# A change to a kernel

A Trainium2 kernel in raw Bass for eight cores. Each change is traced through the code before it is run; then its result is given, and at the end why.

## The inputs

From the reference program:

~~~python
D_MODEL = 2048
BATCH = 1
SEQ = 512
DEPTH = 1
D_MIX = D_MODEL
D_ATTN = D_MIX // 2
D_CONV = D_MIX - D_ATTN
ATTN_HEAD_DIM = 64
ATTN_VALUE_DIM = 2 * ATTN_HEAD_DIM
N_ATTN_HEADS = D_ATTN // ATTN_VALUE_DIM
QK_COLS = N_ATTN_HEADS * 2 * ATTN_HEAD_DIM
V_COLS = N_ATTN_HEADS * ATTN_VALUE_DIM
GLU_COLS = 2 * D_CONV
D_IN_PROJ = 2 * QK_COLS + V_COLS + GLU_COLS
CONV_WIDTH = 31
QUERY_BLOCK = 128
REL_BUCKETS = 32
REL_MAX_EXACT = REL_BUCKETS // 2
REL_MAX_DISTANCE = 128
PEER_HEADS = 8
PEER_N_KEYS = 128
PEER_N_EXPERTS = PEER_N_KEYS * PEER_N_KEYS
PEER_KEY_DIM = 256
PEER_HALF_DIM = PEER_KEY_DIM // 2
PEER_TOPK = 16
PEER_TOKEN_BLOCK = 128
LN_EPS = 1e-5
DEEPNORM_ALPHA = (2.0 * DEPTH) ** 0.25
DEEPNORM_BETA = (8.0 * DEPTH) ** -0.25
kernel_name = "hybrid_diffattn_conformer_peer_deepnorm"
_drawn_inputs = setup_inputs
def setup_inputs(seed: int = 0) -> dict:
    key = jax.random.key(seed)
    ks = jax.random.split(key, 24)
    f32 = jnp.float32
    nrm = lambda k, shape: jax.random.normal(k, shape, f32)
    L = DEPTH
    return {
        "x": nrm(ks[0], (BATCH, SEQ, D_MODEL)),
        "w_in": nrm(ks[1], (L, D_MODEL, D_IN_PROJ)) * D_MODEL ** -0.5,
        "b_glu": 0.02 * nrm(ks[2], (L, GLU_COLS)),
        "conv_w": nrm(ks[3], (L, CONV_WIDTH, D_CONV)) * CONV_WIDTH ** -0.5,
        "conv_b": 0.02 * nrm(ks[4], (L, D_CONV)),
        "conv_ln_g": 1.0 + 0.02 * nrm(ks[5], (L, D_CONV)),
        "conv_ln_b": 0.02 * nrm(ks[6], (L, D_CONV)),
        "lambda_q1": 0.1 * nrm(ks[7], (L, ATTN_HEAD_DIM)),
        "lambda_k1": 0.1 * nrm(ks[8], (L, ATTN_HEAD_DIM)),
        "lambda_q2": 0.1 * nrm(ks[9], (L, ATTN_HEAD_DIM)),
        "lambda_k2": 0.1 * nrm(ks[10], (L, ATTN_HEAD_DIM)),
        "subln_g": 1.0 + 0.02 * nrm(ks[11], (L, ATTN_VALUE_DIM)),
        "rel_bias": 0.1 * nrm(ks[12], (REL_BUCKETS, N_ATTN_HEADS)),
        "w_out": nrm(ks[13], (L, D_MIX, D_MODEL)) * (D_MIX ** -0.5) * DEEPNORM_BETA,
        "ln1_g": 1.0 + 0.02 * nrm(ks[14], (L, D_MODEL)),
        "ln1_b": 0.02 * nrm(ks[15], (L, D_MODEL)),
        "peer_wq": nrm(ks[16], (L, D_MODEL, PEER_HEADS * PEER_KEY_DIM)) * D_MODEL ** -0.5,
        "peer_keys": nrm(ks[17], (L, PEER_HEADS, 2, PEER_N_KEYS, PEER_HALF_DIM)) * PEER_HALF_DIM ** -0.5,
        "peer_u": nrm(ks[18], (L, PEER_N_EXPERTS, D_MODEL)) * D_MODEL ** -0.5,
        "peer_v": nrm(ks[19], (L, PEER_N_EXPERTS, D_MODEL)) * DEEPNORM_BETA,
        "ln2_g": 1.0 + 0.02 * nrm(ks[20], (L, D_MODEL)),
        "ln2_b": 0.02 * nrm(ks[21], (L, D_MODEL)),
    }
def setup_inputs(seed=0):
    import zlib
    import numpy as np
    out = dict(_drawn_inputs(seed))
    spreads = {}
    factors = {'b_glu': 2.91,
     'conv_ln_g': 2.832,
     'conv_ln_b': 3.117,
     'lambda_q2': 3.453,
     'lambda_k2': 5.172,
     'ln2_g': 8.247,
     'ln2_b': 7.945,
     'lambda_q1': 3.561,
     'lambda_k1': 4.627,
     'subln_g': 2.932}
    for name, (base, spread) in spreads.items():
        noise = np.random.default_rng([zlib.crc32(name.encode()), seed]).standard_normal(out[name].shape)
        drawn = base * np.exp(spread * noise) if base else spread * noise
        out[name] = __import__('jax').numpy.asarray(drawn.astype(out[name].dtype))
    for name, factor in factors.items():
        out[name] = (out[name] * factor).astype(out[name].dtype)
    return out
~~~

## The kernel

This version passes the check below. Parts that the changes do not touch are left out, as marked.

~~~python
import math
from contextlib import ExitStack
import numpy as np
import concourse.bass as bass
from concourse import mybir
from concourse.alu_op_type import AluOpType as ALU
F32 = mybir.dt.float32
F32R = mybir.dt.float32r
U32 = mybir.dt.uint32
ACT = mybir.ActivationFunctionType
AX_X = mybir.AxisListType.X
CORES = 8
P = 128
T = 512
OWN = T // CORES
D = 2048
KT = D // P
CB = 512
HEADS = 8
DH = 64
DC = 1024
CT = DC // P
TAPS = 31
HALO = TAPS - 1
CONV_T = HALO + OWN
CH_PAR = TAPS + 5
BUCKETS = 32
MAX_EXACT = BUCKETS // 2
MAX_DISTANCE = 128
PH = 8
NK = 128
TOPK = 16
EPS = 1e-5
ALPHA = 2.0 ** 0.25
LAMBDA_INIT = 0.8 - 0.6 * math.exp(-0.3 * 0)
MASKED = -1.0e30
TAKEN = -3.0e38
QK_COLS = HEADS * 2 * DH
V_COL0 = 2 * QK_COLS
GLU_COL0 = V_COL0 + HEADS * 2 * DH
BV = OWN - 1 + T
LN_DVE = 3
LK, UK = 4, 2
RAW_SLOTS = 6
HI_SLOTS = 6
KEY_SLOTS = 4
SLOT_BYTES = LK * 512 * 4
ROOMS = RAW_SLOTS + KEY_SLOTS + 4
BLOCK_UNITS = KT // UK
LOADS = ("KGGGGG" * 2 + "KGGGGGG" + "K" + "Q" * 8 + "KKKK" + "OOOO" + "XOXOXX"
         + "V" * 8 + "OO" + "A" * 8 + "W" * 16)
UNITS = len(LOADS) * LK // UK
def at(kind, n):
    return 2 * [l for l, k in enumerate(LOADS) if k == kind][n // 2] + n % 2
def unit(u):
    return LOADS[u // 2], 2 * LOADS[:u // 2].count(LOADS[u // 2]) + u % 2
U_WQ = at("W", 0)
WIDE = [u for u in range(UNITS) if unit(u)[0] in "GKX"]
def wide_before(u):
    return sum(w < u for w in WIDE)
PRODUCTS = ((0, 0), (0, 1), (1, 0))
K_BANKS = (0, 1, 2, 3)
GLU_BANKS = (4, 5, 4, 5)
GLU_T_BANKS = (6, 7)
Q_BANKS = (4, 5)
QT_BANKS = (6, 4)
CONV_BANK, LOGIT_BANK, TURN_BANK = 4, 6, 7
PX_BANKS = (0, 1)
PV_BANKS = (6, 7, 0, 1)
AT_BANK = 6
ACC = (5, 4, 3, 2)
X1_BANKS = (6, 7, 0, 1)
QP_BANKS = (0, 1)
SC_BANKS = (6, 7)
TAIL = 96
REST = T - TAIL
PARTS = ((0, 2), (2, 4), (4, 8), (8, 12), (12, 16))
PART_AT = {("K", 0): 0, ("K", 1): 1, ("G", 2): 2, ("G", 4): 3, ("G", 6): 4, ("K", 2): 2, ("K", 4): 3, ("K", 6): 4}
SLOTS = 4 * TOPK
SPREADS = 8
ROUTE_AFTER = {1: 8, 2: 14, 3: 22}
GATES_LATER = 3
FIRST_ROWS = 4
FIRST_LATE = U_WQ + 12
# ... lines 85 to 97 left out
FREE_AT = ([-1] * RAW_SLOTS + [at("K", KT - 1)] * KEY_SLOTS
           + [at("O", 0), at("O", 3), at("O", 7), at("V", KT - 1)])
def load_slots():
    free = list(FREE_AT)
    slots = []
    for l in range(UNITS // 2):
        slots.append(min(range(ROOMS), key=lambda s: free[s]))
        free[slots[-1]] = 2 * l + 1
    before = [max((k for k in range(l) if slots[k] == slots[l]), default=None) for l in range(len(slots))]
    return slots, before
# ... lines 108 to 115 left out
    def __init__(self, eng, sem):
        self.eng, self.sem, self.total = eng, sem, 0
    def __call__(self, ins):
        self.total += 1
        return ins.then_inc(self.sem, 1)
    def wait(self, behind=0):
        if self.total > behind:
            self.eng.wait_ge(self.sem, self.total - behind)
def layer(nc, x_tailT, x_restT, x_loads, x_own, par, lam_rows, weights, rel_bias_t,
          gb_first, keys_t, peer_u, peer_v, gb_second, out):
    bias_rows = nc.dram_tensor("bias_rows", [HEADS, BV], F32, kind="Internal")
    BASE, END = 16512, 229344
    top = [BASE]
    def place(name, shape, dt, at=None):
        size = (int(np.prod(shape[1:])) * 4 + 31) // 32 * 32
        if at is None:
            at = top[0]
            top[0] += size
        assert at + size <= END, (name, at + size - END)
        return nc.alloc_sbuf_tensor_at(name, shape, dt, offset=at), at, at + size
    def fixed(name, shape, dt):
        return place(name, shape, dt)[0]
    actT, ACTT = place("actT", [P, KT, 2, T], F32R)[:2]
    RAW = place("rows", [P, RAW_SLOTS, LK, CB], F32)[1]
    hi, HI, HI_END = place("hi", [P, HI_SLOTS, UK, CB], F32R)
# ... lines 141 to 147 left out
    PR_END = top[0]
    ex, EX, EX_END = place("ex", [P, 2, T], F32)
    bias_t, BIAS, BIAS_END = place("bias_t", [P, 2, T], F32)
    qblk, QBLK = place("qblk", [P, HEADS, 2 * OWN], F32)[:2]
    x_tail, X_TAIL = place("x_tail", [P, KT, TAIL], F32)[:2]
    mixT = place("mixT", [P, KT, OWN], F32, X_TAIL)[0]
    x1T = place("x1T", [P, KT, OWN], F32, HI + 2 * 2 * D * 2)[0]
    conv_in, CONV_IN, _ = place("conv_in", [P, CT, CONV_T], F32)
# ... lines 156 to 163 left out
    alpha_id = fixed("alpha_id", [OWN, P], F32)
    ones = fixed("ones", [P, P], F32)
    pair_sum = fixed("pair_sum", [P, OWN], F32)
    jmat = fixed("jmat", [P, 2, OWN], F32)
    iota_top = fixed("iota_top", [P, TOPK], F32)
    conv_mu, e_ = place("conv_mu", [P, OWN], F32, MISC + CB * 4)[0::2]
    conv_std, e_ = place("conv_std", [P, OWN], F32, e_)[0::2]
# ... lines 171 to 176 left out
    ln_stats = fixed("ln_stats", [OWN, 4, 6], F32)
    ln_mv = fixed("ln_mv", [OWN, 2], F32)
    ln_rstd = fixed("ln_rstd", [OWN, 1], F32)
    ln_shift = fixed("ln_shift", [OWN, 1], F32)
    x_rest, e_ = place("x_rest", [P, KT, REST], F32, KT_AT)[0::2]
    assert e_ <= PT_END
    rel_t, e_ = place("rel_t", [HEADS, BUCKETS], F32, EX)[0::2]
    bv, e_ = place("bv", [HEADS, BV], F32, e_)[0::2]
    lam_in, e_ = place("lam_in", [P, 4, DH], F32, e_)[0::2]
    lam_pr, e_ = place("lam_pr", [P, 2, DH], F32, e_)[0::2]
    lam_s, e_ = place("lam_s", [P, 2], F32, e_)[0::2]
    neg_lam, e_ = place("neg_lam", [P, 1], F32, e_)[0::2]
# ... lines 189 to 195 left out
    x1, e_ = place("x1", [P, D], F32, KT_AT + SLOT_BYTES)[0::2]
    assert e_ <= PT
    keysT, LATER = place("keysT", [P, 2 * PH, NK], F32, PX + SLOT_BYTES)[0::2]
    gb1 = place("gb1", [OWN, 2, D], F32, PT)[0]
# ... lines 200 to 202 left out
    qpT, e_ = place("qpT", [P, 2, 4, OWN], F32, LATER)[0::2]
    sc2, e_ = place("sc2", [P, 2, NK], F32, e_)[0::2]
    cand, e_ = place("cand", [P, 1, TOPK * TOPK], F32, e_)[0::2]
    cand2, e_ = place("cand2", [P, 1, TOPK * TOPK], F32, e_)[0::2]
    spread, e_ = place("spread", [P, SPREADS, OWN], F32, e_)[0::2]
    assert e_ <= LOW_END
    sq_junk = place("sq_junk", [P, HEADS // 2, P], F32, LOW_END)[0]
    qs2, e_ = place("qs2", [P, 2, CB], F32, LOW_END)[0::2]
    top_v, e_ = place("top_v", [P, 2, TOPK], F32, e_)[0::2]
    top_i, e_ = place("top_i", [P, 2, TOPK], U32, e_)[0::2]
    top_f, e_ = place("top_f", [P, 2, TOPK], F32, e_)[0::2]
    best_v, e_ = place("best_v", [P, 1, TOPK], F32, e_)[0::2]
    best_c, e_ = place("best_c", [P, 1, TOPK], U32, e_)[0::2]
    pick_u, e_ = place("pick_u", [P, 2, TOPK], U32, e_)[0::2]
    pick_f, e_ = place("pick_f", [P, 2, TOPK], F32, e_)[0::2]
    ij, e_ = place("ij", [P, 2, TOPK], F32, e_)[0::2]
    name_f, e_ = place("name_f", [P, TOPK], F32, e_)[0::2]
    gate, e_ = place("gate", [P, SLOTS], F32, e_)[0::2]
    gsum, e_ = place("gsum", [P, 2], F32, e_)[0::2]
    idx, e_ = place("idx", [P, SLOTS], U32, e_)[0::2]
    dots, e_ = place("dots", [P, SLOTS], F32, e_)[0::2]
    gelu, e_ = place("gelu", [P, SLOTS], F32, e_)[0::2]
    assert e_ <= PX_END
    gb2, e_ = place("gb2", [OWN, 2, D], F32, HI)[0::2]
    assert e_ <= HI_END
    slot_of, load_before = load_slots()
    ring = sorted(range(ROOMS), key=lambda s: max(l for l in range(UNITS // 2) if slot_of[l] == s))
    u_slots, v_slots = ring[0:1] + ring[2:5], ring[1:2] + ring[5:]
    def row_buffer(s):
        return raw[s][:, :, :].rearrange("p j c -> p (j c)")
    ctx = ExitStack()
    with ctx:
        psum = ctx.enter_context(nc.psum_tensor("psum", [P, 8, CB], F32))
        def sem(name):
            return ctx.enter_context(nc.semaphore(name))
# ... lines 238 to 260 left out
        at_rec, map_w, p_ps, p_hi, p_lo = sem("at_rec"), sem("map_w"), sem("p_ps"), sem("p_hi"), sem("p_lo")
# ... lines 262 to 264 left out
        own_in, gb1_in, gb2_in, keys_in = sem("own_in"), sem("gb1_in"), sem("gb2_in"), sem("keys_in")
        low_ok, res_step, ln_stat = sem("low_ok"), sem("res_step"), sem("ln_stat")
        ln_mvs, ln_std, ln_r, ln_c, ln_y, ln_z, ln_zg, ln_yp = (sem(n) for n in (
            "ln_mvs", "ln_std", "ln_r", "ln_c", "ln_y", "ln_z", "ln_zg", "ln_yp"))
# ... lines 269 to 272 left out
        v_in = [sem(f"v_in{s}") for s in range(len(v_slots))]
        dot_ok, gelu_ok, spread_ok, v_used = (sem(n) for n in ("dot_ok", "gelu_ok", "spread_ok", "v_used"))
        alpha_ok, sum_ok, y_out = sem("alpha_ok"), sem("sum_ok"), sem("y_out")
        PARAMS = 3 * 16
        def wait_low(eng, u):
            eng.wait_ge(unit_lo, wide_before(u) + 1)
        def wait_normed(eng, which, c):
            if c < LN_DVE:
                eng.wait_ge(ln_y, which * LN_DVE + c + 1)
            else:
                eng.wait_ge(ln_yp, which + 1)
        def unit_rows(u, slots):
            l, k0 = u * UK // LK, u * UK % LK
            return slots[slot_of[l]][:, k0:k0 + UK, :]
        def unit_raw(u):
            return unit_rows(u, raw)
        def unit_low(u):
            return unit_rows(u, raw_low)
        block = ctx.enter_context(nc.Block())
        @block.sync
        def _(sp):
            def source(l):
                if LOADS[l] == "X":
                    return x_loads[LOADS[:l].count("X")]
                return weights[l - LOADS[:l].count("X")]
            def load(l):
                s = slot_of[l]
                if load_before[l] is not None:
                    sp.wait_ge(unit_used, 2 * load_before[l] + 2)
                elif homes[s] == MISC:
                    sp.wait_ge(cl_mul, 1)
                elif homes[s] == EX:
                    sp.wait_ge(p_ps, HEADS)
                elif s >= RAW_SLOTS:
                    sp.wait_ge(unit_used, FREE_AT[s] + 1)
                sp.dma_start(row_buffer(s), source(l)).then_inc(raw_in[s], 16)
            def load_x(i, dst, src, arrived):
                k0, k1 = PARTS[i]
                sp.dma_start(dst[:, k0:k1, :], src[:, k0:k1, :]).then_inc(arrived[i], 16)
            def load_window(u):
                window_parts(u, lambda i: load_x(i, x_tail, x_tailT, tail_in),
                             lambda i: load_x(i, x_rest, x_restT, rest_in))
            for n in range(2):
                load_window(n)
                half = slice(n * UK * CB, (n + 1) * UK * CB)
                sp.dma_start(row_buffer(slot_of[0])[:, half], source(0)[:, half]).then_inc((first_in, raw_in[slot_of[0]])[n], 16)
            for l in range(1, UNITS // 2):
                load_window(2 * l)
                load(l)
            sp.wait_ge(unit_used, UNITS)
            sp.dma_start(gb2[:, :, :], gb_second).then_inc(gb2_in, 16)
            for c in range(4):
                wait_normed(sp, 1, c)
                sp.dma_start(out[:, c * CB:(c + 1) * CB], x1[0:OWN, c * CB:(c + 1) * CB]).then_inc(y_out, 16)
            sp.wait_ge(y_out, 4 * 16)
        @block.gpsimd
        def _(pool):
            nc.gpsimd.memset(ident[:, :], 0.0).then_inc(consts, 1)
            nc.gpsimd.memset(ones[:, :], 1.0).then_inc(consts, 1)
            nc.gpsimd.memset(pair_sum[:, :], 0.0).then_inc(consts, 1)
            nc.gpsimd.iota(iota_top[:, :], pattern=[[1, TOPK]], base=0, channel_multiplier=0,
                           allow_small_or_imprecise_dtypes=True).then_inc(consts, 1)
            nc.gpsimd.memset(qblk[:, :, :], 0.0).then_inc(q_zero, 1)
            pool.wait_ge(consts, 4)
            nc.gpsimd.affine_select(out=ident[:, :], in_=ident[:, :], compare_op=ALU.not_equal, fill=1.0,
                                    base=0, pattern=[[-1, P]], channel_multiplier=1).then_inc(consts, 1)
            for half in range(2):
                nc.gpsimd.affine_select(out=pair_sum[:, :], in_=pair_sum[:, :], compare_op=ALU.not_equal, fill=1.0,
                                        base=-half * OWN, pattern=[[-1, OWN]], channel_multiplier=1).then_inc(consts, 1)
                pool.wait_ge(consts, 6 + half)
            def mask_bias(h):
                pool.wait_ge(bias_in[h % 2], 32 * (h // 2 + 1))
                b = bias_t[:, h % 2, :]
                nc.gpsimd.tensor_tensor(b, b, pad_s, ALU.add).then_inc(bias_ok, 1)
            def gamma_beta(which, gb, gb_sem):
                pool.wait_ge(gb_sem, 16)
                pool.wait_ge(ln_z, which + 1)
                a = x1[0:OWN, LN_DVE * CB:D]
                nc.gpsimd.tensor_tensor(a, a, gb[:, 0, LN_DVE * CB:D], ALU.mult).then_inc(ln_zg, 1)
                pool.wait_ge(ln_zg, which + 1)
                nc.gpsimd.tensor_tensor(a, a, gb[:, 1, LN_DVE * CB:D], ALU.add).then_inc(ln_yp, 1)
            def gather(table, slots, arrived, j):
                s = j % len(slots)
                if j < len(slots):
                    pool.wait_ge(unit_used, 2 * max(l for l in range(UNITS // 2) if slot_of[l] == slots[s]) + 2)
                nc.gpsimd.indirect_dma_start(row_buffer(slots[s]), None, table[0],
                                             bass.IndirectOffsetOnAxis(idx[:, j:j + 1], 0)).then_inc(arrived[s], 16)
            def gather_u(j):
                if j % TOPK == 0 and j or j == 1:
                    pool.wait_ge(idx_ok, j // TOPK + 1)
                if j >= len(u_slots):
                    pool.wait_ge(dot_ok, j - len(u_slots) + 1)
                gather(peer_u, u_slots, u_in, j)
            def gather_v(j):
                if j >= len(v_slots):
                    pool.wait_ge(v_used, j - len(v_slots) + 1)
                gather(peer_v, v_slots, v_in, j)
            pool.wait_ge(par_in, PARAMS)
            for h in range(HEADS):
                mask_bias(h)
            gamma_beta(0, gb1, gb1_in)
            pool.wait_ge(idx_first, 1)
            gather_u(0)
            gather_v(0)
            for j in range(1, FIRST_ROWS):
                gather_u(j)
            u, v = FIRST_ROWS, 1
            while v < SLOTS:
                if u < SLOTS:
                    gather_u(u)
                    u += 1
                ready = u - 1 if u < SLOTS else SLOTS
                for _ in range(min(2, ready - v)):
                    gather_v(v)
                    v += 1
            gamma_beta(1, gb2, gb2_in)
        @block.scalar
        def _(act):
            def high(u):
                l = u * UK // LK
                if u == 0:
                    act.wait_ge(first_in, 16)
                else:
                    act.wait_ge(raw_in[slot_of[l]], 16 * slot_of[:l + 1].count(slot_of[l]))
                n = wide_before(u)
                if n >= HI_SLOTS:
                    act.wait_ge(unit_used, WIDE[n - HI_SLOTS] + 1)
                nc.scalar.activation(hi[:, n % HI_SLOTS, :, :], unit_raw(u), ACT.Copy).then_inc(unit_hi, 1)
# ... lines 401 to 430 left out
            def conv_mean():
                act.wait_ge(cl_sum, 1)
                nc.scalar.activation(conv_mu[:, :], psum[:, CONV_BANK, 0:OWN], ACT.Copy, scale=1.0 / DC).then_inc(cl_mu, 1)
            def conv_squares():
                act.wait_ge(cl_sub, 1)
                nc.scalar.activation(conv_sq[:, :, :], conv_y[:, :, :], ACT.Square).then_inc(cl_sq, 1)
            def conv_deviation():
                act.wait_ge(cl_sum, 2)
                nc.scalar.activation(conv_std[:, :], psum[:, CONV_BANK, 0:OWN], ACT.Sqrt, scale=1.0 / DC, bias=EPS).then_inc(cl_std, 1)
# ... lines 440 to 483 left out
            def load_residual():
                act.dma_start(x1[0:OWN, :], x_own).then_inc(own_in, 16)
            def load_first_norm():
                act.wait_ge(unit_used, at("V", 0))
                act.dma_start(gb1[:, :, :], gb_first).then_inc(gb1_in, 16)
            def load_sub_keys():
                act.wait_ge(unit_used, at("V", KT - 1) + 1)
                act.dma_start(keysT[:, :, :], keys_t).then_inc(keys_in, 16)
            def low_rows(cb):
                act.wait_ge(unit_used, at("A", 4 * cb + 3) + 1)
                nc.scalar.activation(low_half[:, cb, :], psum[OWN:P, ACC[cb], :], ACT.Copy).then_inc(low_ok, 1)
            def centre(which):
                act.wait_ge(ln_mvs, which + 1)
                nc.scalar.activation(ln_rstd[:, :], ln_mv[:, 1:2], ACT.Sqrt, bias=EPS).then_inc(ln_std, 1)
                act.wait_ge(ln_r, 2 * which + 2)
                a = x1[0:OWN, LN_DVE * CB:D]
                nc.scalar.activation(a, a if which == 0 else psum[0:OWN, ACC[LN_DVE], :], ACT.Identity, scale=ln_rstd[:, :], bias=ln_shift[:, :]).then_inc(ln_z, 1)
            def keep_x1T(c):
                act.wait_ge(x1_t, c + 1)
                nc.scalar.activation(x1T[:, 4 * c:4 * c + 4, :], psum[:, X1_BANKS[c], 0:4 * OWN].rearrange("p (k t) -> p k t", k=4),
                                     ACT.Copy).then_inc(x1T_ok, 1)
            def x1_copy():
                for c in range(4):
                    wait_normed(act, 0, c)
                nc.scalar.activation(x1[OWN:P, :], x1[0:OWN, :], ACT.Copy).then_inc(x1_twin, 1)
            def keep_queries2(g):
                act.wait_ge(unit_used, U_WQ + (g + 1) * BLOCK_UNITS)
                nc.scalar.activation(qs2[:, g % 2, :], psum[:, ACC[g], :], ACT.Copy).then_inc(qs2_ok, 1)
            def gate_exp(g):
                act.wait_ge(diff_ok, g + 1)
                a = gate[:, g * TOPK:(g + 1) * TOPK]
                nc.scalar.activation(a, a, ACT.Exp).then_inc(g_exp, 1)
# ... lines 516 to 522 left out
            def then(kind, n, task, *args):
                after[at(kind, n)].append(lambda: task(*args))
            def when_used(kind, n, task, *args):
                after[follow(kind, n)].append(lambda: task(*args))
# ... lines 527 to 567 left out
            then("O", 15, keep_attn)
            for cb in range(4):
                then("A", 4 * cb + 3, low_rows, cb)
            then("W", 5, centre, 0)
            for c in range(4):
                then("W", 5, keep_x1T, c)
            for g in range(3):
# ... lines 575 to 584 left out
            for j in range(SLOTS):
                act.wait_ge(dot_ok, j + 1)
                nc.scalar.activation(gelu[:, j:j + 1], dots[:, j:j + 1], ACT.Gelu).then_inc(gelu_ok, 1)
                for g, dots_before in ROUTE_AFTER.items():
                    if j == dots_before:
                        gate_exp(g)
            nc.scalar.activation(ms[:, 1:2], ms[:, 0:1], ACT.Sqrt)
            centre(1)
        @block.tensor
        def _(pe):
            def parts(u):
                return hi[:, wide_before(u) % HI_SLOTS, :, :], unit_low(u)
# ... lines 597 to 734 left out
            def keep_clock(n, bank):
                for _ in range(n):
                    nc.tensor.matmul(psum[:, bank, 0:P], ones[:, :], ones[:, :], start=True, stop=True)
            def x1_transposes(c):
                wait_normed(pe, 0, c)
                for k in range(4):
                    last = nc.tensor.transpose(psum[:, X1_BANKS[c], k * OWN:(k + 1) * OWN],
                                               x1[0:OWN, (4 * c + k) * P:(4 * c + k + 1) * P], ident[0:OWN, 0:OWN])
                last.then_inc(x1_t, 1)
# ... lines 744 to 759 left out
            def then(kind, n, task, *args):
                after[at(kind, n)].append(lambda: task(*args))
# ... lines 762 to 824 left out
            def add_rows(j):
                pe.wait_ge(spread_ok, j + 1)
                pe.wait_ge(v_in[j % len(v_slots)], 16 * (j // len(v_slots) + 1))
                for c in range(4):
                    last = nc.tensor.matmul(psum[0:OWN, ACC[c], :], spread[:, j % SPREADS, :],
                                            row_buffer(v_slots[j % len(v_slots)])[:, c * CB:(c + 1) * CB],
                                            start=False, stop=j == SLOTS - 1)
                    if j == SLOTS - 1:
                        last.then_inc(sum_ok, 1)
                if j < SLOTS - 1:
                    last.then_inc(v_used, 1)
            pe.wait_ge(qs2_ok, 4)
            for c in range(4):
                nc.tensor.matmul(psum[0:OWN, ACC[c], :], alpha_id[:, 0:OWN], x1[0:OWN, c * CB:(c + 1) * CB], start=True, stop=False)
            for j in range(SLOTS):
                add_rows(j)
                if j == SLOTS - 3:
                    keep_clock(10, QP_BANKS[0])
        @block.vector
        def _(dve):
            def low(u):
                dve.wait_ge(unit_hi, wide_before(u) + 1)
                nc.vector.tensor_tensor(unit_low(u), unit_raw(u), hi[:, wide_before(u) % HI_SLOTS, :, :].bitcast(F32),
                                        ALU.subtract).then_inc(unit_lo, 1)
            def tail_low(i):
                dve.wait_ge(tail_hi, i + 1)
# ... lines 851 to 896 left out
                def of_channel(n):
                    return chan[:, half, n:n + 1].broadcast_to([P, 4, OWN])
                def products(tap):
                    return conv_pr[tap % 3][:, :, :]
# ... lines 901 to 920 left out
            def over_channels(t):
                return t[:, :].unsqueeze(1).broadcast_to([P, CT, OWN])
            def sum_tiles(src):
                return nc.vector.reduce_sum(conv_s[:, 0 if src is conv_y else 1, :], src[:, :, :].rearrange("p c t -> p t c"), AX_X)
# ... lines 925 to 959 left out
            def head_norm():
# ... lines 961 to 967 left out
                dve.wait_ge(attn_n, 2)
                nc.vector.tensor_tensor(a3, a3, sub_g.unsqueeze(1).broadcast_to([P, HEADS // 2, P]), ALU.mult).then_inc(attn_ok, 1)
            residual = Steps(dve, res_step)
            def add_mix(cb):
# ... lines 972 to 974 left out
                residual(nc.vector.tensor_tensor(cols, psum[0:OWN, ACC[cb], :], low_half[:, cb, :], ALU.add))
                residual.wait()
                nc.vector.bn_stats(ln_stats[:, cb, :], cols).then_inc(ln_stat, 1)
            def layer_norm(which, gb, gb_sem):
                dve.wait_ge(ln_stat, 4 * (which + 1))
                nc.vector.bn_aggr(ln_mv[:, :], ln_stats[:, :, :].rearrange("p a s -> p (a s)")).then_inc(ln_mvs, 1)
                dve.wait_ge(ln_std, which + 1)
                nc.vector.reciprocal(ln_rstd[:, :], ln_rstd[:, :]).then_inc(ln_r, 1)
                dve.wait_ge(ln_r, 2 * which + 1)
                nc.vector.scalar_tensor_tensor(ln_shift[:, :], ln_mv[:, 0:1], -1.0, ln_rstd[:, :], ALU.mult, ALU.mult).then_inc(ln_r, 1)
                dve.wait_ge(gb_sem, 16)
            def scale_columns(which, gb, c, src):
                a = x1[0:OWN, c * CB:(c + 1) * CB]
                nc.vector.scalar_tensor_tensor(a, src, ln_mv[:, 0:1], gb[:, 0, c * CB:(c + 1) * CB],
                                               ALU.subtract, ALU.mult).then_inc(ln_c, 1)
                dve.wait_ge(ln_c, which * LN_DVE + c + 1)
                nc.vector.scalar_tensor_tensor(a, a, ln_rstd[:, :], gb[:, 1, c * CB:(c + 1) * CB],
                                               ALU.mult, ALU.add).then_inc(ln_y, 1)
            def first_norm():
                layer_norm(0, gb1, gb1_in)
                scale_columns(0, gb1, 0, x1[0:OWN, 0 * CB:1 * CB])
                scale_columns(0, gb1, 1, x1[0:OWN, 1 * CB:2 * CB])
                scale_columns(0, gb1, 2, x1[0:OWN, 2 * CB:3 * CB])
            route = Steps(dve, rt)
            def top16(values, spare, best, where, n, with_best=None):
                for r in range(n):
                    route(nc.vector.max(best[:, r, 0:8], values[:, r, :]))
                route.wait()
                for r in range(n):
                    route(nc.vector.match_replace(spare[:, r, :], best[:, r, 0:8], values[:, r, :], TAKEN))
                for r in range(n):
                    route(nc.vector.max_index(where[:, r, 0:8], best[:, r, 0:8], values[:, r, :]))
                if with_best:
                    route.wait()
                    with_best()
                else:
                    route.wait(n)
                for r in range(n):
                    route(nc.vector.max(best[:, r, 8:16], spare[:, r, :]))
                route.wait()
                for r in range(n):
                    route(nc.vector.max_index(where[:, r, 8:16], best[:, r, 8:16], spare[:, r, :]))
            def join_queries2(g):
                dve.wait_ge(qp_ps, g + 1)
                both = psum[:, QP_BANKS[g % 2], :].rearrange("p (r n t) -> p r t n", r=4, n=2)
                nc.vector.reduce_sum(qpT[:, g % 2, :, :], both, AX_X).then_inc(qp_ok, 1)
# ... lines 1021 to 1026 left out
            def route_head(g):
                dve.wait_ge(sc_ps, 1 if g == 0 else PH // 2)
                route.wait()
                found = psum[:, SC_BANKS[g % 2], g // 2 * 2 * NK:(g // 2 + 1) * 2 * NK].rearrange("p (r n) -> p r n", r=2)
                top16(found, sc2, top_v, top_i, 2, first_expert if g == 0 else None)
                route.wait()
                first = bass.AP(top_v, 0, [[2 * TOPK, P], [1, TOPK], [0, TOPK]])
                second = bass.AP(top_v, TOPK, [[2 * TOPK, P], [0, TOPK], [1, TOPK]])
                route(nc.vector.tensor_tensor(cand[:, 0, :].rearrange("p (a b) -> p a b", a=TOPK), first, second, ALU.add))
                route(nc.vector.tensor_copy(top_f[:, :, :], top_i[:, :, :]))
                route.wait()
                top16(cand, cand2, best_v, best_c, 1)
                route.wait()
                route(nc.vector.tensor_scalar(pick_u[:, 0, :], best_c[:, 0, :], 4, None, ALU.logical_shift_right))
                route(nc.vector.tensor_scalar(pick_u[:, 1, :], best_c[:, 0, :], 15, None, ALU.bitwise_and))
                route.wait()
                route(nc.vector.tensor_copy(pick_f[:, :, :], pick_u[:, :, :]))
                route.wait()
                one = [t[:, 0, :].rearrange("p (k a) -> p k a", k=TOPK) for t in (cand, cand2)]
                for half in range(2):
                    rank = bass.AP(pick_f, half * TOPK, [[2 * TOPK, P], [1, TOPK], [0, TOPK]])
                    places = bass.AP(iota_top, 0, [[TOPK, P], [0, TOPK], [1, TOPK]])
                    route(nc.vector.tensor_tensor(one[half], rank, places, ALU.is_equal))
                for half in range(2):
                    names = bass.AP(top_f, half * TOPK, [[2 * TOPK, P], [0, TOPK], [1, TOPK]])
                    route.wait(1)
                    route(nc.vector.tensor_tensor(one[half], one[half], names, ALU.mult))
                for half in range(2):
                    route.wait(1)
                    route(nc.vector.reduce_sum(ij[:, half, :], one[half], AX_X))
                route.wait()
                route(nc.vector.scalar_tensor_tensor(name_f[:, :], ij[:, 0, :], float(NK), ij[:, 1, :], ALU.mult, ALU.add))
                route.wait()
                s = slice(g * TOPK, (g + 1) * TOPK)
                known = 1 if g == 0 else 0
                nc.vector.tensor_copy(idx[:, g * TOPK + known:(g + 1) * TOPK], name_f[:, known:]).then_inc(idx_ok, 1)
                nc.vector.tensor_tensor(gate[:, s], best_v[:, 0, :], bass.AP(best_v, 0, [[TOPK, P], [0, TOPK]]),
                                        ALU.subtract).then_inc(diff_ok, 1)
            def gates(g):
                e = gate[:, g * TOPK:(g + 1) * TOPK]
                dve.wait_ge(g_exp, g + 1)
                route(nc.vector.reduce_sum(gsum[:, 0:1], e, AX_X))
                route.wait()
                route(nc.vector.reciprocal(gsum[:, 1:2], gsum[:, 0:1]))
                route.wait()
                nc.vector.tensor_scalar(e, e, gsum[:, 1:2], None, ALU.mult).then_inc(gate_ok, 1)
# ... lines 1073 to 1087 left out
            def then(kind, n, task, *args):
                after[at(kind, n)].append(lambda: task(*args))
            def when_used(kind, n, task, *args):
                after[follow(kind, n)].append(lambda: task(*args))
# ... lines 1092 to 1149 left out
            for u in range(FIRST_LATE, UNITS):
                if u == FIRST_LATE:
                    gates(0)
                    dve.wait_ge(x1_twin, 1)
                if u in (U_WQ + 21, U_WQ + 29):
                    join_queries2((u - U_WQ) // 8 - 1)
                if u % 4 == 3:
# ... lines 1157 to 1168 left out
                        route_head(g)
                    if j == dots_before + GATES_LATER:
                        gates(g)
            for c in range(4):
                dve.wait_ge(sum_ok, c + 1)
                nc.vector.bn_stats(ln_stats[:, c, :], psum[0:OWN, ACC[c], :]).then_inc(ln_stat, 1)
            layer_norm(1, gb2, gb2_in)
            for c in range(LN_DVE):
                scale_columns(1, gb2, c, psum[0:OWN, ACC[c], :])
def in_slot_order(rows):
    return rows.reshape(-1, P, rows.shape[1]).transpose(1, 0, 2).reshape(P, LK * CB)
def weight_loads(w_in, w_out, wq):
    loads = []
    for l, kind in enumerate(LOADS):
        n = 2 * LOADS[:l].count(kind)
        b, r = divmod(n, BLOCK_UNITS)
        w, col = w_in, 0
        if kind == "X":
            continue
        if kind == "G":
            b, col = (2, 0, 3, 1)[b], GLU_COL0
        elif kind == "K" and n < BLOCK_UNITS:
            col = QK_COLS
        elif kind == "K":
            row, col = n % 4 * LK * P, QK_COLS + CB + (n - BLOCK_UNITS) // 4 * CB // 2
            loads.append(in_slot_order(w[row:row + 2 * LK * P, col:col + CB // 2]))
            continue
        elif kind == "V":
            col = V_COL0
        elif kind in "OA":
            w, b, r = w_out, n // 4, n % 4 + (CT // UK if kind == "O" else 0)
        elif kind == "W":
            w = wq
        row, col = r * UK * P, col + b * CB
        loads.append(in_slot_order(w[row:row + LK * P, col:col + CB]))
    return np.stack(loads)
def kernel(x, w_in, b_glu, conv_w, conv_b, conv_ln_g, conv_ln_b, lambda_q1, lambda_k1, lambda_q2, lambda_k2, subln_g,
# ... lines 1206 to 1208 left out
    x = np.asarray(x)[0]
    def twice(g, b):
        return np.broadcast_to(np.stack([np.asarray(g)[0], np.asarray(b)[0]]), (OWN, 2, D))
    channels = np.concatenate([np.asarray(conv_w)[0], np.asarray(conv_b), np.asarray(conv_ln_g), np.asarray(conv_ln_b),
                               np.asarray(b_glu)[0].reshape(2, DC)]).reshape(CH_PAR, CT, P).transpose(2, 1, 0).reshape(P, CT * CH_PAR)
    by_pairs = np.asarray(peer_wq).reshape(D, 2, PH // 2, CB // 2).transpose(0, 2, 1, 3).reshape(D, D)
    shared = {
        "weights": weight_loads(np.asarray(w_in)[0], np.asarray(w_out)[0], by_pairs), "peer_u": peer_u, "peer_v": peer_v,
        "lam_rows": np.broadcast_to(np.concatenate([np.asarray(a) for a in (lambda_q1, lambda_k1, lambda_q2, lambda_k2)]), (P, 4, DH)),
        "gb_first": twice(ln1_g, ln1_b), "gb_second": twice(ln2_g, ln2_b),
        "rel_bias_t": np.asarray(rel_bias).T,
        "keys_t": np.asarray(peer_keys)[0].reshape(2 * PH, NK, P).transpose(2, 0, 1),
    }
# ... lines 1222 to 1238 left out
    args = {n: nc.dram_tensor(n, a.shape, F32, kind="ExternalInput").ap() for n, a in in_maps[0].items()}
    out = nc.dram_tensor("out", (OWN, D), F32, kind="ExternalOutput").ap()
# ... lines 1241 to 1244 left out
~~~

## The check

Each version is built for the chip and then run in the instruction-level simulator with its race detector on. The run must end, and the outputs must be finite and agree with the reference within bounds. A version can fail by a data race, a semaphore race, a deadlock, NaN or inf, wrong values, a read of memory that it has not written, or a refusal by the build. The simulator fills memory that was never written with NaN and refuses most reads of bytes that still belong to an earlier tile. The race detector takes semaphore waits and drains, with what follows from them, as order. Queue order serves between TensorE's matmuls and transposes, except in the row-tile case below; on another engine it does not order a compute instruction's write after an earlier compute instruction's read, whatever the distance. It also counts as data races, when nothing orders them, two engines on one PSUM bank and 32-partition quadrant, reads included; two matmuls from different row tiles of one tiling mode into one bank and quadrant; and two Pool instructions in which different Q7 cores both read or both write the same 16 partitions, the cores being counted from each operand's start partition. A wait on an engine's compute instruction covers its earlier compute instructions. Most reads of SBUF or PSUM bytes last written under another tensor's name are refused, padding included.

## Change 1, to the kernel above

~~~diff
--- before.py
+++ after.py
@@ -40,6 +40,8 @@
 GLU_COL0 = V_COL0 + HEADS * 2 * DH
 BV = OWN - 1 + T
 LN_DVE = 3
+HALF = D // 2
+LAST_CUTS = (0, CB, CB + CB // 2, HALF)
 LK, UK = 4, 2
 RAW_SLOTS = 6
 HI_SLOTS = 6
@@ -149,7 +151,8 @@
     ex, EX, EX_END = place("ex", [P, 2, T], F32)
     bias_t, BIAS, BIAS_END = place("bias_t", [P, 2, T], F32)
     qblk, QBLK = place("qblk", [P, HEADS, 2 * OWN], F32)[:2]
-    x_tail, X_TAIL = place("x_tail", [P, KT, TAIL], F32)[:2]
+    x_tail, X_TAIL, MOMENTS_END = place("x_tail", [P, KT, TAIL], F32)
+    MOMENTS = X_TAIL + KT * OWN * 4
     mixT = place("mixT", [P, KT, OWN], F32, X_TAIL)[0]
     x1T = place("x1T", [P, KT, OWN], F32, HI + 2 * 2 * D * 2)[0]
     conv_in, CONV_IN, _ = place("conv_in", [P, CT, CONV_T], F32)
@@ -208,6 +211,12 @@
     assert e_ <= LOW_END
     sq_junk = place("sq_junk", [P, HEADS // 2, P], F32, LOW_END)[0]
     qs2, e_ = place("qs2", [P, 2, CB], F32, LOW_END)[0::2]
+    y_stats, y_end = place("y_stats", [P, 2, 6], F32, MOMENTS)[0::2]
+    y_mv, y_end = place("y_mv", [P, 2], F32, y_end)[0::2]
+    y_own = [place(f"y_own{n}", [P, 1], F32, y_end + n * 32)[0] for n in range(4)]
+    assert y_end + 4 * 32 <= MOMENTS_END
+    half_sum = jmat[:, 0, :]
+    y = x1[:, 0:HALF]
     top_v, e_ = place("top_v", [P, 2, TOPK], F32, e_)[0::2]
     top_i, e_ = place("top_i", [P, 2, TOPK], U32, e_)[0::2]
     top_f, e_ = place("top_f", [P, 2, TOPK], F32, e_)[0::2]
@@ -223,7 +232,7 @@
     dots, e_ = place("dots", [P, SLOTS], F32, e_)[0::2]
     gelu, e_ = place("gelu", [P, SLOTS], F32, e_)[0::2]
     assert e_ <= PX_END
-    gb2, e_ = place("gb2", [OWN, 2, D], F32, HI)[0::2]
+    gb2, e_ = place("gb2", [P, 2, HALF], F32, HI)[0::2]
     assert e_ <= HI_END
     slot_of, load_before = load_slots()
     ring = sorted(range(ROOMS), key=lambda s: max(l for l in range(UNITS // 2) if slot_of[l] == s))
@@ -273,14 +282,25 @@
         v_in = [sem(f"v_in{s}") for s in range(len(v_slots))]
         dot_ok, gelu_ok, spread_ok, v_used = (sem(n) for n in ("dot_ok", "gelu_ok", "spread_ok", "v_used"))
         alpha_ok, sum_ok, y_out = sem("alpha_ok"), sem("sum_ok"), sem("y_out")
+        y_stat, y_moments, y_halves, y_var, y_std, y_step = (sem(n) for n in ("y_stat", "y_moments", "y_halves", "y_var", "y_std", "y_step"))
+        y_shift, y_cols, y_z, y_zg, y_pool = (sem(n) for n in ("y_shift", "y_cols", "y_z", "y_zg", "y_pool"))
+        half_ok = sem("half_ok")
         PARAMS = 3 * 16
         def wait_low(eng, u):
             eng.wait_ge(unit_lo, wide_before(u) + 1)
-        def wait_normed(eng, which, c):
+        def wait_normed(eng, c):
             if c < LN_DVE:
-                eng.wait_ge(ln_y, which * LN_DVE + c + 1)
+                eng.wait_ge(ln_y, c + 1)
             else:
-                eng.wait_ge(ln_yp, which + 1)
+                eng.wait_ge(ln_yp, 1)
+        def store_half(eng, h):
+            for n in range(3):
+                if n < 2:
+                    eng.wait_ge(y_cols, n + 1)
+                else:
+                    eng.wait_ge(y_pool, 1)
+                a, b = LAST_CUTS[n], LAST_CUTS[n + 1]
+                eng.dma_start(out[:, h * HALF + a:h * HALF + b], y[h * OWN:(h + 1) * OWN, a:b]).then_inc(y_out, 16)
         def unit_rows(u, slots):
             l, k0 = u * UK // LK, u * UK % LK
             return slots[slot_of[l]][:, k0:k0 + UK, :]
@@ -321,10 +341,8 @@
                 load(l)
             sp.wait_ge(unit_used, UNITS)
             sp.dma_start(gb2[:, :, :], gb_second).then_inc(gb2_in, 16)
-            for c in range(4):
-                wait_normed(sp, 1, c)
-                sp.dma_start(out[:, c * CB:(c + 1) * CB], x1[0:OWN, c * CB:(c + 1) * CB]).then_inc(y_out, 16)
-            sp.wait_ge(y_out, 4 * 16)
+            store_half(sp, 0)
+            sp.wait_ge(y_out, 6 * 16)
         @block.gpsimd
         def _(pool):
             nc.gpsimd.memset(ident[:, :], 0.0).then_inc(consts, 1)
@@ -344,13 +362,20 @@
                 pool.wait_ge(bias_in[h % 2], 32 * (h // 2 + 1))
                 b = bias_t[:, h % 2, :]
                 nc.gpsimd.tensor_tensor(b, b, pad_s, ALU.add).then_inc(bias_ok, 1)
-            def gamma_beta(which, gb, gb_sem):
-                pool.wait_ge(gb_sem, 16)
-                pool.wait_ge(ln_z, which + 1)
+            def gamma_beta():
+                pool.wait_ge(gb1_in, 16)
+                pool.wait_ge(ln_z, 1)
                 a = x1[0:OWN, LN_DVE * CB:D]
-                nc.gpsimd.tensor_tensor(a, a, gb[:, 0, LN_DVE * CB:D], ALU.mult).then_inc(ln_zg, 1)
-                pool.wait_ge(ln_zg, which + 1)
-                nc.gpsimd.tensor_tensor(a, a, gb[:, 1, LN_DVE * CB:D], ALU.add).then_inc(ln_yp, 1)
+                nc.gpsimd.tensor_tensor(a, a, gb1[:, 0, LN_DVE * CB:D], ALU.mult).then_inc(ln_zg, 1)
+                pool.wait_ge(ln_zg, 1)
+                nc.gpsimd.tensor_tensor(a, a, gb1[:, 1, LN_DVE * CB:D], ALU.add).then_inc(ln_yp, 1)
+            def last_columns():
+                pool.wait_ge(gb2_in, 16)
+                pool.wait_ge(y_z, 1)
+                cols = slice(LAST_CUTS[2], HALF)
+                nc.gpsimd.tensor_tensor(y[:, cols], y[:, cols], gb2[:, 0, cols], ALU.mult).then_inc(y_zg, 1)
+                pool.wait_ge(y_zg, 1)
+                nc.gpsimd.tensor_tensor(y[:, cols], y[:, cols], gb2[:, 1, cols], ALU.add).then_inc(y_pool, 1)
             def gather(table, slots, arrived, j):
                 s = j % len(slots)
                 if j < len(slots):
@@ -370,7 +395,7 @@
             pool.wait_ge(par_in, PARAMS)
             for h in range(HEADS):
                 mask_bias(h)
-            gamma_beta(0, gb1, gb1_in)
+            gamma_beta()
             pool.wait_ge(idx_first, 1)
             gather_u(0)
             gather_v(0)
@@ -385,7 +410,7 @@
                 for _ in range(min(2, ready - v)):
                     gather_v(v)
                     v += 1
-            gamma_beta(1, gb2, gb2_in)
+            last_columns()
         @block.scalar
         def _(act):
             def high(u):
@@ -492,19 +517,27 @@
             def low_rows(cb):
                 act.wait_ge(unit_used, at("A", 4 * cb + 3) + 1)
                 nc.scalar.activation(low_half[:, cb, :], psum[OWN:P, ACC[cb], :], ACT.Copy).then_inc(low_ok, 1)
-            def centre(which):
-                act.wait_ge(ln_mvs, which + 1)
+            def centre():
+                act.wait_ge(ln_mvs, 1)
                 nc.scalar.activation(ln_rstd[:, :], ln_mv[:, 1:2], ACT.Sqrt, bias=EPS).then_inc(ln_std, 1)
-                act.wait_ge(ln_r, 2 * which + 2)
+                act.wait_ge(ln_r, 2)
                 a = x1[0:OWN, LN_DVE * CB:D]
-                nc.scalar.activation(a, a if which == 0 else psum[0:OWN, ACC[LN_DVE], :], ACT.Identity, scale=ln_rstd[:, :], bias=ln_shift[:, :]).then_inc(ln_z, 1)
+                nc.scalar.activation(a, a, ACT.Identity, scale=ln_rstd[:, :], bias=ln_shift[:, :]).then_inc(ln_z, 1)
+            def last_norm():
+                act.wait_ge(y_var, 1)
+                nc.scalar.activation(y_own[2][:, :], y_own[1][:, :], ACT.Sqrt, bias=EPS).then_inc(y_std, 1)
+                act.wait_ge(y_shift, 1)
+                act.wait_ge(gelu_ok, SLOTS)
+                cols = slice(LAST_CUTS[2], HALF)
+                nc.scalar.activation(y[:, cols], psum[:, ACC[1], LAST_CUTS[2] - CB:HALF - CB], ACT.Identity,
+                                     scale=y_own[2][:, :], bias=y_own[3][:, :]).then_inc(y_z, 1)
             def keep_x1T(c):
                 act.wait_ge(x1_t, c + 1)
                 nc.scalar.activation(x1T[:, 4 * c:4 * c + 4, :], psum[:, X1_BANKS[c], 0:4 * OWN].rearrange("p (k t) -> p k t", k=4),
                                      ACT.Copy).then_inc(x1T_ok, 1)
             def x1_copy():
                 for c in range(4):
-                    wait_normed(act, 0, c)
+                    wait_normed(act, c)
                 nc.scalar.activation(x1[OWN:P, :], x1[0:OWN, :], ACT.Copy).then_inc(x1_twin, 1)
             def keep_queries2(g):
                 act.wait_ge(unit_used, U_WQ + (g + 1) * BLOCK_UNITS)
@@ -568,7 +601,7 @@
             then("O", 15, keep_attn)
             for cb in range(4):
                 then("A", 4 * cb + 3, low_rows, cb)
-            then("W", 5, centre, 0)
+            then("W", 5, centre)
             for c in range(4):
                 then("W", 5, keep_x1T, c)
             for g in range(3):
@@ -589,7 +622,8 @@
                     if j == dots_before:
                         gate_exp(g)
             nc.scalar.activation(ms[:, 1:2], ms[:, 0:1], ACT.Sqrt)
-            centre(1)
+            last_norm()
+            store_half(act, 1)
         @block.tensor
         def _(pe):
             def parts(u):
@@ -736,7 +770,7 @@
                 for _ in range(n):
                     nc.tensor.matmul(psum[:, bank, 0:P], ones[:, :], ones[:, :], start=True, stop=True)
             def x1_transposes(c):
-                wait_normed(pe, 0, c)
+                wait_normed(pe, c)
                 for k in range(4):
                     last = nc.tensor.transpose(psum[:, X1_BANKS[c], k * OWN:(k + 1) * OWN],
                                                x1[0:OWN, (4 * c + k) * P:(4 * c + k + 1) * P], ident[0:OWN, 0:OWN])
@@ -825,21 +859,31 @@
             def add_rows(j):
                 pe.wait_ge(spread_ok, j + 1)
                 pe.wait_ge(v_in[j % len(v_slots)], 16 * (j // len(v_slots) + 1))
-                for c in range(4):
-                    last = nc.tensor.matmul(psum[0:OWN, ACC[c], :], spread[:, j % SPREADS, :],
-                                            row_buffer(v_slots[j % len(v_slots)])[:, c * CB:(c + 1) * CB],
-                                            start=False, stop=j == SLOTS - 1)
+                for b in range(2):
+                    for h in range(2):
+                        last = nc.tensor.matmul(psum[h * OWN:(h + 1) * OWN, ACC[b], :], spread[:, j % SPREADS, :],
+                                                row_buffer(v_slots[j % len(v_slots)])[:, (2 * h + b) * CB:(2 * h + b + 1) * CB],
+                                                start=False, stop=j == SLOTS - 1)
                     if j == SLOTS - 1:
                         last.then_inc(sum_ok, 1)
                 if j < SLOTS - 1:
                     last.then_inc(v_used, 1)
+            def join_halves():
+                pe.wait_ge(half_ok, 1)
+                pe.wait_ge(y_moments, 1)
+                for h in range(2):
+                    last = nc.tensor.matmul(psum[h * OWN:(h + 1) * OWN, SC_BANKS[0], 0:2], half_sum, y_mv[:, :], start=True, stop=True)
+                last.then_inc(y_halves, 1)
             pe.wait_ge(qs2_ok, 4)
-            for c in range(4):
-                nc.tensor.matmul(psum[0:OWN, ACC[c], :], alpha_id[:, 0:OWN], x1[0:OWN, c * CB:(c + 1) * CB], start=True, stop=False)
+            for b in range(2):
+                for h in range(2):
+                    nc.tensor.matmul(psum[h * OWN:(h + 1) * OWN, ACC[b], :], alpha_id[:, 0:OWN],
+                                     x1[0:OWN, (2 * h + b) * CB:(2 * h + b + 1) * CB], start=True, stop=False)
             for j in range(SLOTS):
                 add_rows(j)
                 if j == SLOTS - 3:
                     keep_clock(10, QP_BANKS[0])
+            join_halves()
         @block.vector
         def _(dve):
             def low(u):
@@ -975,26 +1019,22 @@
                 residual(nc.vector.tensor_tensor(cols, psum[0:OWN, ACC[cb], :], low_half[:, cb, :], ALU.add))
                 residual.wait()
                 nc.vector.bn_stats(ln_stats[:, cb, :], cols).then_inc(ln_stat, 1)
-            def layer_norm(which, gb, gb_sem):
-                dve.wait_ge(ln_stat, 4 * (which + 1))
+            def scale_columns(c):
+                cols = slice(c * CB, (c + 1) * CB)
+                a = x1[0:OWN, cols]
+                nc.vector.scalar_tensor_tensor(a, a, ln_mv[:, 0:1], gb1[:, 0, cols], ALU.subtract, ALU.mult).then_inc(ln_c, 1)
+                dve.wait_ge(ln_c, c + 1)
+                nc.vector.scalar_tensor_tensor(a, a, ln_rstd[:, :], gb1[:, 1, cols], ALU.mult, ALU.add).then_inc(ln_y, 1)
+            def first_norm():
+                dve.wait_ge(ln_stat, 4)
                 nc.vector.bn_aggr(ln_mv[:, :], ln_stats[:, :, :].rearrange("p a s -> p (a s)")).then_inc(ln_mvs, 1)
-                dve.wait_ge(ln_std, which + 1)
+                dve.wait_ge(ln_std, 1)
                 nc.vector.reciprocal(ln_rstd[:, :], ln_rstd[:, :]).then_inc(ln_r, 1)
-                dve.wait_ge(ln_r, 2 * which + 1)
+                dve.wait_ge(ln_r, 1)
                 nc.vector.scalar_tensor_tensor(ln_shift[:, :], ln_mv[:, 0:1], -1.0, ln_rstd[:, :], ALU.mult, ALU.mult).then_inc(ln_r, 1)
-                dve.wait_ge(gb_sem, 16)
-            def scale_columns(which, gb, c, src):
-                a = x1[0:OWN, c * CB:(c + 1) * CB]
-                nc.vector.scalar_tensor_tensor(a, src, ln_mv[:, 0:1], gb[:, 0, c * CB:(c + 1) * CB],
-                                               ALU.subtract, ALU.mult).then_inc(ln_c, 1)
-                dve.wait_ge(ln_c, which * LN_DVE + c + 1)
-                nc.vector.scalar_tensor_tensor(a, a, ln_rstd[:, :], gb[:, 1, c * CB:(c + 1) * CB],
-                                               ALU.mult, ALU.add).then_inc(ln_y, 1)
-            def first_norm():
-                layer_norm(0, gb1, gb1_in)
-                scale_columns(0, gb1, 0, x1[0:OWN, 0 * CB:1 * CB])
-                scale_columns(0, gb1, 1, x1[0:OWN, 1 * CB:2 * CB])
-                scale_columns(0, gb1, 2, x1[0:OWN, 2 * CB:3 * CB])
+                dve.wait_ge(gb1_in, 16)
+                for c in range(LN_DVE):
+                    scale_columns(c)
             route = Steps(dve, rt)
             def top16(values, spare, best, where, n, with_best=None):
                 for r in range(n):
@@ -1150,6 +1190,8 @@
             for u in range(FIRST_LATE, UNITS):
                 if u == FIRST_LATE:
                     gates(0)
+                    dve.wait_ge(p_ps, HEADS)
+                    nc.vector.tensor_scalar(half_sum, pair_sum[:, :], 0.5, None, ALU.mult).then_inc(half_ok, 1)
                     dve.wait_ge(x1_twin, 1)
                 if u in (U_WQ + 21, U_WQ + 29):
                     join_queries2((u - U_WQ) // 8 - 1)
@@ -1169,12 +1211,32 @@
                         route_head(g)
                     if j == dots_before + GATES_LATER:
                         gates(g)
-            for c in range(4):
-                dve.wait_ge(sum_ok, c + 1)
-                nc.vector.bn_stats(ln_stats[:, c, :], psum[0:OWN, ACC[c], :]).then_inc(ln_stat, 1)
-            layer_norm(1, gb2, gb2_in)
-            for c in range(LN_DVE):
-                scale_columns(1, gb2, c, psum[0:OWN, ACC[c], :])
+            last = Steps(dve, y_step)
+            for b in range(2):
+                dve.wait_ge(sum_ok, b + 1)
+                nc.vector.bn_stats(y_stats[:, b, :], psum[:, ACC[b], :]).then_inc(y_stat, 1)
+            dve.wait_ge(y_stat, 2)
+            nc.vector.bn_aggr(y_mv[:, :], y_stats[:, :, :].rearrange("p a s -> p (a s)")).then_inc(y_moments, 1)
+            dve.wait_ge(y_moments, 1)
+            dve.wait_ge(y_halves, 1)
+            mean, var = psum[:, SC_BANKS[0], 0:1], psum[:, SC_BANKS[0], 1:2]
+            last(nc.vector.tensor_tensor(y_own[0][:, :], y_mv[:, 0:1], mean, ALU.subtract))
+            last.wait()
+            nc.vector.scalar_tensor_tensor(y_own[1][:, :], y_own[0][:, :], y_own[0][:, :], var, ALU.mult, ALU.add).then_inc(y_var, 1)
+            last(nc.vector.tensor_copy(y_mv[:, 0:1], mean))
+            dve.wait_ge(y_std, 1)
+            last(nc.vector.reciprocal(y_own[2][:, :], y_own[2][:, :]))
+            last.wait()
+            nc.vector.scalar_tensor_tensor(y_own[3][:, :], y_mv[:, 0:1], -1.0, y_own[2][:, :], ALU.mult, ALU.mult).then_inc(y_shift, 1)
+            dve.wait_ge(gb2_in, 16)
+            for n in range(2):
+                cols = slice(LAST_CUTS[n], LAST_CUTS[n + 1])
+                if n == 1:
+                    dve.wait_ge(y_z, 1)
+                last(nc.vector.scalar_tensor_tensor(y[:, cols], psum[:, ACC[n], 0:LAST_CUTS[n + 1] - LAST_CUTS[n]], y_mv[:, 0:1], gb2[:, 0, cols],
+                                                    ALU.subtract, ALU.mult))
+                last.wait()
+                nc.vector.scalar_tensor_tensor(y[:, cols], y[:, cols], y_own[2][:, :], gb2[:, 1, cols], ALU.mult, ALU.add).then_inc(y_cols, 1)
 def in_slot_order(rows):
     return rows.reshape(-1, P, rows.shape[1]).transpose(1, 0, 2).reshape(P, LK * CB)
 def weight_loads(w_in, w_out, wq):
@@ -1209,13 +1271,16 @@
     x = np.asarray(x)[0]
     def twice(g, b):
         return np.broadcast_to(np.stack([np.asarray(g)[0], np.asarray(b)[0]]), (OWN, 2, D))
+    def twice_by_halves(g, b):
+        both = np.stack([np.asarray(g)[0], np.asarray(b)[0]]).reshape(2, 2, HALF)
+        return np.repeat(both.transpose(1, 0, 2), OWN, axis=0)
     channels = np.concatenate([np.asarray(conv_w)[0], np.asarray(conv_b), np.asarray(conv_ln_g), np.asarray(conv_ln_b),
                                np.asarray(b_glu)[0].reshape(2, DC)]).reshape(CH_PAR, CT, P).transpose(2, 1, 0).reshape(P, CT * CH_PAR)
     by_pairs = np.asarray(peer_wq).reshape(D, 2, PH // 2, CB // 2).transpose(0, 2, 1, 3).reshape(D, D)
     shared = {
         "weights": weight_loads(np.asarray(w_in)[0], np.asarray(w_out)[0], by_pairs), "peer_u": peer_u, "peer_v": peer_v,
         "lam_rows": np.broadcast_to(np.concatenate([np.asarray(a) for a in (lambda_q1, lambda_k1, lambda_q2, lambda_k2)]), (P, 4, DH)),
-        "gb_first": twice(ln1_g, ln1_b), "gb_second": twice(ln2_g, ln2_b),
+        "gb_first": twice(ln1_g, ln1_b), "gb_second": twice_by_halves(ln2_g, ln2_b),
         "rel_bias_t": np.asarray(rel_bias).T,
         "keys_t": np.asarray(peer_keys)[0].reshape(2 * PH, NK, P).transpose(2, 0, 1),
     }
~~~

### Trace

**Step 1. The hunks in order.**
- Constants: `HALF` = 1024, `LAST_CUTS` = (0, 512, 768, 1024).
- `x_tail` also yields its end; `MOMENTS = X_TAIL + KT * OWN * 4`.
- New `y_stats`, `y_mv` and four `y_own` at `MOMENTS`; `half_sum` is `jmat[:, 0, :]`; `y` is `x1[:, 0:HALF]`.
- `gb2` becomes `[P, 2, HALF]`.
- Twelve semaphores; `wait_normed` loses `which`; new `store_half`.
- SP stores half 0 and waits for 96.
- Pool: `gamma_beta` for the first norm only, then `last_columns`.
- ACT: `centre` for the first norm only, then `last_norm` and `store_half(act, 1)`.
- PE: sums go to banks 5 and 4 on 128 partitions; `join_halves` uses bank 6.
- DVE: first norm inlined, `half_sum` scaled, last norm rewritten.
- Host: `twice_by_halves`.

**Step 2. New addresses.** `mixT` occupies 16·64·4 = 4096 bytes of `x_tail`'s 6144. The moments take 64 + 32 + 4·32 = 224 bytes from offset 4096, below 6144, so they miss `mixT` and the following `conv_in`. The separate `y_end` leaves `e_` for `top_v` at the end of `qs2`. `gb2` takes 8192 bytes at `HI`; `x1T` starts at `HI` + 16384. No printed tensor conflicts. Placements on the omitted lines are unseen.

**Step 3. Are moment bytes written before they are read?** `bn_stats` fills `y_stats[:, 0, :]` and `[:, 1, :]`, six values each. `bn_aggr` waits `y_stat` 2, reads all twelve and writes both columns of `y_mv`. `y_own[0]`, `[1]`, `[2]` and `[3]` are written by subtraction, variance, Sqrt and shift before their readers. No padding is read. The old `x_tail` users belong to the projection stage, far upstream of the `sum_ok` that DVE waits on.

**Step 4. `half_sum`.** May it overwrite a live `jmat`? DVE executes `dve.wait_ge(p_ps, HEADS)` before `tensor_scalar(half_sum, pair_sum[:, :], 0.5, ...)`. The map code is left out, so its `jmat` reads cannot be quoted; the load into `EX` also treats `p_ps` at `HEADS` as the end of that stage. Pool finished `pair_sum` (`consts` 7) before `mask_bias`, whose `bias_ok` feeds the maps. PE's read is closed by `pe.wait_ge(half_ok, 1)`. Both `half_sum` and `y_mv` are F32, with shapes [128,64] and [128,2].

**Step 5. PE accumulation.** Before the first trip, `qs2_ok` 4 proves that ACT copied all four query banks out. The start matmuls for b = 0 write bank 5: h = 0 to partitions 0–63 from x1 columns 0:512, h = 1 to 64–127 from 1024:1536. For b = 1, bank 4 gets 512:1024 and 1536:2048. Does the second `start=True` clear the first half's bits? The Trainium skill's PSUM page limits the clear to the bank and the written quadrants: 0–1 for h = 0, 2–3 for h = 1. Later rows then add.

At j = 0, j = 31 and j = 63 the four row slices are (2h+b)·512, covering 0:2048 once each. K stays 64 for the start and 128 for the rows, all from row 0; only the column tile changes, and different column tiles may share a bank on disjoint partitions. At j = 63 `sum_ok` rises once after each bank's two matmuls, to 2. For j < 63 `v_used` follows the fourth matmul, so buffer reuse in `gather_v` is still covered.

**Step 6. Bank conflicts.** DVE reads bank 5 at `sum_ok` 1 while PE writes bank 4: separate banks. Bank 6 was last read by `route_head` on DVE; `join_halves` waits `y_moments`, a later DVE instruction, which covers it. DVE reads bank 6 only after `y_halves`, incremented on the second matmul. ACT reads bank 4, columns 256:512, after `y_shift`; DVE meanwhile reads bank 5. For n = 1 DVE waits `y_z` before touching bank 4. This overlap closes.

**Step 7. Arithmetic.** `pair_sum` has ones at p = t and p = t + 64, so 0.5 times the product gives the mean of the two half means and of the two half variances, on both partition halves. Then d = m_h − mean, and d·d + var is the full variance, because both halves deviate equally. Sqrt with EPS and the reciprocal give rstd; the shift is −mean·rstd. DVE computes (v − mean)·gamma·rstd + beta; ACT and Pool compute (v·rstd + shift)·gamma + beta. These agree.

**Step 8. DVE hazards.** Step 1 reads `y_mv[:, 0:1]`; `last.wait()` precedes the variance and also orders the later `tensor_copy` into `y_mv`. PE's read of it is ordered by `y_halves`. Reciprocal is step 3, after `y_std`; `last.wait()` at 3 covers the copied mean and rstd. Column steps 4 and 5 each have a wait before their in-place second instruction. No instruction has two PSUM inputs, and every operand starts at partition 0.

**Step 9. Overwriting x1.** Can a dot still be reading `x1` when `y` is written? Queue order on DVE would not order that write. ACT waits `dot_ok` 64 before `last_norm`, whose Sqrt gives `y_std`; DVE waits `y_std`, so all dots are finished. PE's reads of `x1` precede `sum_ok`, and `x1_copy` precedes `x1_twin`. ACT's own write also follows `y_shift`. Pool follows `y_z`, touches only 768:1024, and waits `y_zg` between its two operations; both use the same partition-to-core map.

**Step 10. `gb2` and host layout.** The host reshape is [gamma/beta, half, 1024], transposed to [half, gamma/beta, 1024] and repeated 64 times: 128 rows matching partition halves. The load waits `unit_used` at `UNITS`; DVE and Pool both wait `gb2_in` 16. GpSimd operands are all SBUF.

**Step 11. Stores and cycles.** Pieces 0:512, 512:768 and 768:1024 wait `y_cols` 1, 2 and `y_pool` 1, for both halves. Six transfers total 96 on `y_out`, and SP waits for exactly that. The chain sum_ok, moments, halves, variance, std, shift, `y_z`, columns has no back edge. The inlined first norm keeps `ln_stat` 4, `ln_std` 1, `ln_r` 1 and 2, and `ln_c` 1 to 3. Printed `wait_normed` and `centre` callers match the new signatures.

**Step 12. Weighing.** No fault follows from the printed lines. The riskiest access is the 128-partition write to `y` over `x1`, closed by `dot_ok` 64 through `y_std`; next is the reuse of `jmat`, guarded by `p_ps` at `HEADS` with its readers unseen. The forecast is a pass.

Verdict before the run: it passes the check (chance of passing: 87 in 100).

### Result

The version passed the check. It also gave the right result on a Trainium2 chip.

## Why change 1 passed

A near version failed with a data race:

~~~text
PsumBankConflict: PSUM bank conflict (core 0): DVE READ(psum) and the earlier Activation READ(psum) both use PSUM bank 4, partitions 0-31, and nothing orders them: the earlier instruction is Activation instruction #247 and engine DVE is only synchronized with Activation instructions through #246.
Prior Instruction I-1405 : ACT Activation wait:S[gelu_ok]>=64 out=[dt.float32@x1_125_set+768:[[2048, 128], [1, 256]]] in=[dt.float32@psum_set+2304:[[4096, 128], [1, 256]], dt.float32@y_own3_143_set:[[1, 128], [1, 1]], dt.float32@y_own2_142_set:[[1, 128], [1, 1]], 0] func=ActivationFunctionType.Identity  update:S[y_z]++1
[cut]
~~~

From that version to this one:

~~~diff
--- before.py
+++ after.py
@@ -1232,4 +1232,6 @@
             for n in range(2):
                 cols = slice(LAST_CUTS[n], LAST_CUTS[n + 1])
+                if n == 1:
+                    dve.wait_ge(y_z, 1)
                 last(nc.vector.scalar_tensor_tensor(y[:, cols], psum[:, ACC[n], 0:LAST_CUTS[n + 1] - LAST_CUTS[n]], y_mv[:, 0:1], gb2[:, 0, cols],
                                                     ALU.subtract, ALU.mult))
~~~

The place that could most easily have broken is PSUM bank 4. `last_norm` makes ACT read `psum[:, ACC[1], LAST_CUTS[2] - CB:HALF - CB]`, columns 256:512 of bank 4. DVE's column loop with n = 1 reads columns 0:256 of that bank, on the same 128 partitions. The columns are disjoint, but the rule is per bank and 32-partition quadrant, reads included. The Trainium skill's PSUM page states it, and the message applies it.

In the passing version `dve.wait_ge(y_z, 1)` stands before the n = 1 instructions, and `y_z` is incremented by ACT's Identity activation, so that activation is complete. The n = 0 trip reads bank 5 and needs no such wait.

The near version lacks only that wait. Its message names Activation #247, I-1405: input `psum_set+2304`, which is 4·512 + 256, and update `S[y_z]++1`. DVE was synchronized only through #246, likely the Sqrt whose `y_std` DVE waits on. The printed part of the message does not name the DVE instruction, but after `y_shift` the only DVE instruction in the code that reads bank 4 is the first `scalar_tensor_tensor` of the n = 1 trip, and the added wait stands just before it. The earlier `bn_stats` read of bank 4 is ordered before ACT's read through `y_shift`. No chip run of the near version is shown.

The trace in hindsight. The forecast was right. Step 6 decided it: "For n = 1 DVE waits `y_z` before touching bank 4" is the wait whose absence made the near version fail. Step 12 ranked the write over `x1` as riskiest; the near run shows the bank 4 reads to be a real risk too.



Step 4 rested on left-out readers of `jmat`, and step 9 on the left-out `dot`, whose `x1` reads and `dot_ok` increment are unseen. Step 2 left placements on omitted lines open. The pass settles these three doubts for the simulator's check, and the chip run gave the right result.

To carry over. When a change splits a PSUM bank's columns between ScalarE and VectorE, check that a semaphore wait orders the two accesses even if both are reads of disjoint columns, because the conflict is counted per bank and 32-partition quadrant.
